# A change to a kernel

A Trainium2 kernel in Tile. Each change is traced through the code before it is run; then its result is given, and at the end why.

## The inputs

From the reference program:

~~~python
D_MODEL = 1024
BATCH = 1
SEQ = 512
DEPTH = 2
CHUNK = 64
LEFT_CHUNKS = 8
BAND = (LEFT_CHUNKS + 1) * CHUNK
HEAD_DIM = 64
N_HEADS_A = 8
N_HEADS_C = 8
WIDTH_A = N_HEADS_A * HEAD_DIM
WIDTH_C = N_HEADS_C * HEAD_DIM
POOL_WINDOWS = (2, 4, 8, 16)
N_POOL_GROUPS = 4
POOL_GROUP_DIM = 128
WIDTH_B = N_POOL_GROUPS * POOL_GROUP_DIM
REL_CLIP = 128
N_REL = 2 * REL_CLIP + 1
N_BRANCHES = 3
D_FF = 2816
Q_BLOCK = 128
N_MOD = 9
EPS = 1e-6
NEG_INF = -1e30
SPLIT_SIZES = (WIDTH_A, WIDTH_A, WIDTH_A, WIDTH_B, WIDTH_C, WIDTH_C, WIDTH_C, N_HEADS_C, N_BRANCHES * D_MODEL)
D_IN = sum(SPLIT_SIZES)
SPLIT_POINTS = tuple(int(p) for p in np.cumsum(SPLIT_SIZES)[:-1])
kernel_name = "hybrid_chunk_causal_encoder"
_drawn_inputs = setup_inputs
def setup_inputs(seed: int = 0) -> dict:
    key = jax.random.key(seed)
    ks = jax.random.split(key, 18)
    nrm = lambda k, shape, s: jax.random.normal(k, shape, jnp.float32) * s
    return {
        "x": nrm(ks[0], (BATCH, SEQ, D_MODEL), 1.0),
        "c": nrm(ks[1], (BATCH, D_MODEL), 1.0),
        "w_ada": nrm(ks[2], (DEPTH, D_MODEL, N_MOD * D_MODEL), 0.5 * D_MODEL ** -0.5),
        "b_ada": nrm(ks[3], (DEPTH, N_MOD * D_MODEL), 0.02),
        "norm_gain": 1.0 + nrm(ks[4], (DEPTH, 3, D_MODEL), 0.05),
        "ffn_w_gate": nrm(ks[5], (DEPTH, 2, D_MODEL, D_FF), D_MODEL ** -0.5),
        "ffn_w_up": nrm(ks[6], (DEPTH, 2, D_MODEL, D_FF), D_MODEL ** -0.5),
        "ffn_w_down": nrm(ks[7], (DEPTH, 2, D_FF, D_MODEL), D_FF ** -0.5),
        "w_in": nrm(ks[8], (DEPTH, D_MODEL, D_IN), D_MODEL ** -0.5),
        "qk_gain": 1.0 + nrm(ks[9], (DEPTH, 4, HEAD_DIM), 0.05),
        "rel_bias": nrm(ks[10], (DEPTH, N_HEADS_A, N_REL), 0.5),
        "forget_bias": 1.0 + 3.0 * jax.random.uniform(ks[11], (DEPTH, N_HEADS_C), jnp.float32),
        "w_pool": nrm(ks[12], (DEPTH, N_POOL_GROUPS, POOL_GROUP_DIM, POOL_GROUP_DIM), POOL_GROUP_DIM ** -0.5),
        "pool_scale": 1.0 + nrm(ks[13], (DEPTH, WIDTH_B), 0.05),
        "w_branch": nrm(ks[14], (DEPTH, N_BRANCHES, WIDTH_A, D_MODEL), WIDTH_A ** -0.5),
        "w_out": nrm(ks[15], (DEPTH, D_MODEL, D_MODEL), D_MODEL ** -0.5),
    }
def setup_inputs(seed=0):
    import zlib
    import numpy as np
    out = dict(_drawn_inputs(seed))
    spreads = {}
    factors = {'norm_gain': 2.765, 'qk_gain': 8.0, 'rel_bias': 4.331, 'pool_scale': 5.154}
    for name, (base, spread) in spreads.items():
        noise = np.random.default_rng([zlib.crc32(name.encode()), seed]).standard_normal(out[name].shape)
        drawn = base * np.exp(spread * noise) if base else spread * noise
        out[name] = __import__('jax').numpy.asarray(drawn.astype(out[name].dtype))
    for name, factor in factors.items():
        out[name] = (out[name] * factor).astype(out[name].dtype)
    return out
~~~

## The kernel

This version passes the check below. Parts that the changes do not touch are left out, as marked.

~~~python
import contextlib
import numpy as np
import concourse.bass as bass
import concourse.tile as tile
from concourse import mybir
from concourse.masks import make_identity
F32 = mybir.dt.float32
F32R = mybir.dt.float32r
I32 = mybir.dt.int32
AF = mybir.ActivationFunctionType
ALU = mybir.AluOpType
AX = mybir.AxisListType
P = 128
T = 512
D = 1024
KD = D // P
FF = 2816
KF = FF // P
L = 2
H = 8
HD = 64
NT = T // P
EPS = 1e-6
NEG = -1e30
BIG = 3.0e38
WINDOWS = (2, 4, 8, 16)
FVOFF = (0, 128, 384, 768)
FVLEN = 1280
def encoder_kernel(tc, xT, c, w_ada, b_ada, gains, w_gate, w_up, w_down, w_qkv, w_f, w_ubg,
# ... lines 30 to 32 left out
    def open_pool(**kw):
        p = tc.tile_pool(**kw)
        pools.append(p)
        return p.__enter__()
    cp = open_pool(name="consts", bufs=1)
    sb = open_pool(name="sb", bufs=1)
# ... lines 39 to 42 left out
    NB, NRAW = 17, 2
    def nm(s):
        uid[0] += 1
        return f"{s}_{uid[0]}"
    def st(shape, dt, tag, bufs):
        return sb.tile(shape, dt, tag=tag, bufs=bufs, name=nm(tag))
    WIDE, ENTRY, NARROW = 0, 8, 16
    def duo(shape, tag="w", place=WIDE):
        if tag == "ptb":
            st([P, 8], F32, "pad", 1)
            t, place = st([P, 4 * T], F32R, tag, 2), 0
            st([P, 16], F32, "pad2", 1)
        else:
            t = st([P, 4 * T + 64], F32R, tag, 3)
        n = int(np.prod(shape))
        parts = []
        for base in (0, 2 * T):
            v = t[:, base + place:base + place + n]
            if len(shape) == 2:
                v = v.rearrange("p (a b) -> p a b", a=shape[0])
            elif len(shape) == 3:
                v = v.rearrange("p (a b c) -> p a b c", a=shape[0], b=shape[1])
            parts.append(v)
        return parts
    def acc(shape=(P, T)):
        return ps.tile(list(shape), F32, tag="acc", bufs=4, name=nm("acc"))
    def mmt(shape=(P, T)):
        return ps.tile(list(shape), F32, tag="mm", bufs=4, name=nm("mm"))
    def blk(tag, dt=F32R):
        bufs = {"xv": 4, "v2": 4, "b": NB}[tag]
        return st([P, 2, T], dt, tag, bufs)
    def t1(cols=T):
        return st([P, cols], F32, "t1", 2)
    def t2(cols=T):
        return st([P, cols], F32, "t2", 3)
# ... lines 78 to 80 left out
    class Task:
        def __init__(self, due, fn, group=None):
            self.due, self.fn, self.group = due, fn, group
        def run(self):
            fn, self.fn = self.fn, None
            if fn is not None:
                fn()
    def later(delay, fn, group=None):
        t = Task(pe[0] + delay, fn, group)
        tasks.append(t)
        return t
    def poll(everything=False, group=None):
        if polling[0]:
            return
        polling[0] = True
        while True:
            ready = [t for t in tasks if t.fn is None or everything or t.due <= pe[0]
                     or (group is not None and t.group == group)]
            if not ready:
                break
            t = min(ready, key=lambda z: z.due)
            tasks.remove(t)
            t.run()
        polling[0] = False
    def triple(o, lh, ll, rh, rl, start, stop):
        poll()
        mm(o, lh, rh, start=start, stop=False)
        mm(o, lh, rl, start=False, stop=False)
        mm(o, ll, rh, start=False, stop=stop)
        pe[0] += 3.0 * max(o.shape[-1], 256) / T
    def add_product(o, lefts, rights, start):
        for k, ((lh, ll), (rh, rl)) in enumerate(zip(lefts, rights)):
            poll()
            mm(o, lh, rh, start=start and k == 0, stop=False, skip_group_check=True)
            mm(o, lh, rl, start=False, stop=False, skip_group_check=True)
            mm(o, ll, rh, start=False, stop=k == 3, skip_group_check=True)
            pe[0] += 3.0 * HALF / T
    ident = cp.tile([P, P], F32, name="ident")
    make_identity(nc, ident)
    ones = cp.tile([P, P], F32, name="ones")
    nc.vector.memset(ones, 1.0)
    silc = [st([P, D], F32, "b", NB)]
    sil_dram = dr.tile([1, D], F32, name="sil_dram")
# ... lines 124 to 142 left out
    badac = cp.tile([P, L, 9, KD], F32, name="badac")
    nc.sync.dma_start(badac, b_ada)
    gainc = cp.tile([P, L, 3, KD], F32, name="gainc")
    nc.sync.dma_start(gainc, gains)
    qkgc = cp.tile([P, L, 4], F32, name="qkgc")
    psc = cp.tile([P, L, 4], F32, name="psc")
    fbc = cp.tile([H, L], F32, name="fbc")
    icnt = cp.tile([P, 4, 16], F32, name="icnt")
    qg8 = cp.tile([P, L, 4], F32, name="qg8")
    def late_inputs():
        for tile_, src in ((qkgc, qk_gain), (psc, pool_scale), (fbc, fbias), (icnt, inv_cnt)):
            nc.sync.dma_start(tile_, src)
        nc.sync.dma_start(sil_dram, crow)
        nc.vector.tensor_scalar(qg8, qkgc, HD ** -0.5, None, op0=ALU.mult)
    hhi = cp.tile([P, KD, T], F32R, name="hhi")
    hlo = cp.tile([P, KD, T], F32R, name="hlo")
    x_dram = dr.tile([4, P, 2 * T], F32, name="x_dram")
    fv_dram = [dr.tile([H, FVLEN], F32, name=f"fv_dram{l}") for l in range(L)]
    last = {}
    @contextlib.contextmanager
    def after(what):
        if what in last:
            with tc.issue_after(last[what]):
                yield
        else:
            yield
    modc, apre = badac, gainc
    def mod_step(l, j, d, tag="raw"):
        raw = st([P, D], F32, tag, {"v2": 4, "raw": NRAW, "b": NB}[tag])
        with after("dma"):
            nc.sync.dma_start(raw, w_ada[l, j, d])
        dot = lambda: mod_dot(raw, l, j, d)
        return dot() if in_start[0] else dot
    def mod_dot(raw, l, j, d):
        m = modc[:, l, j, d:d + 1]
        with after("norm"):
# ... lines 179 to 194 left out
    mod_tag = ["v2"]
    loaded = []
    def mod_pop(behind=1):
        mod_flush(behind)
        if mod_ptr[0] < len(mod_queue):
            loaded.append(mod_step(*mod_queue[mod_ptr[0]], mod_tag[0]))
            mod_ptr[0] += 1
    def mod_due(l, j, count):
        return min(len(mod_queue), (l * 9 + j) * 8 + count - 16)
    def mod_flush(behind=0):
        while len(loaded) > behind:
            loaded.pop(0)()
    def mod_need(l, j, count=KD):
        due = mod_due(l, j, count)
        while mod_ptr[0] < due:
            mod_pop(2)
        while mod_ptr[0] - len(loaded) < due:
            loaded.pop(0)()
    MOD_RATE = [1.0]
    in_ffn = [True]
# ... lines 215 to 217 left out
    def behind(engine):
        if engine in gate:
            with tc.issue_after(gate[engine]):
                yield
        else:
            yield
    def side_work(side=True):
        mod_flush()
        if quiet[0] > 0:
            quiet[0] -= 1
            if quiet[0] == 0:
                gate.clear()
        elif side and in_ffn[0] and mod_tag[0] != "raw":
            mod_credit[0] += MOD_RATE[0]
            while mod_credit[0] >= 1.0:
                mod_credit[0] -= 1.0
                mod_pop()
    def wchunk(src, shape, side=True, spare=None, lo_eng=None, place=WIDE):
        lo_eng = lo_eng or nc.vector
        side_work(side)
        raw = st([P] + list(shape), F32, *(("b", NB) if spare else ("raw", NRAW)))
# ... lines 239 to 255 left out
        for _ in range(3):
# ... lines 257 to 265 left out
    def rsqrt(v, n):
        return list(rsqrt_steps(v, n))[-1]
    def xd(d):
        return x_blocks[d // 2][:, d % 2, :]
    HALF = T // 2
    class Norm:
        def __init__(self, l, s, xtag):
            self.l, self.s, self.xtag = l, s, xtag
            self.ssum = st([P, T], F32, "ssum", 1)
            self.xa = [None] * 4
            self.work = [None, None]
            self.state = [0, 0]
            self.pieces = [[], []]
        def sq(self, d, hs):
# ... lines 280 to 295 left out
            nc.scalar.activation(self.xa[d // 2][:, d % 2, cols], x, AF.Identity, scale=apre[:, self.l, self.s, d:d + 1])
        def front(self, hs, bank):
            if self.state[hs] > 0:
                return
            self.state[hs] = 1
            w = self.work[hs]
            pv = bank((P, 2))
            for t in range(2):
                mm(pv[:, t:t + 1], w[:, t * P:(t + 1) * P], ones[:, 0:1], start=True, stop=True)
            v = st([P, 2], F32, "nt_v", 2)
            nc.vector.tensor_scalar(v, pv, 1.0 / D, EPS, op0=ALU.mult, op1=ALU.add)
            r = rsqrt(v, 2)
            for t in range(2):
                nc.vector.tensor_scalar(w[:, HALF + t * P:HALF + (t + 1) * P], ident, r[:, t:t + 1], None, op0=ALU.mult)
        def back(self, hs, bank):
            self.back_start(hs, bank)
            while self.pieces[hs]:
                self.pieces[hs].pop(0)()
        def back_start(self, hs, bank):
# ... lines 315 to 322 left out
            def piece(d):
                b = modc[:, self.l, 3 * self.s, d:d + 1]
                t = self.xa[d // 2][:, d % 2, cols]
                nc.vector.tensor_tensor(t, rb, t, op=ALU.mult)
                hi = hhi[:, d, cols]
                a_ins = nc.scalar.activation(hi, t, AF.Identity, bias=b)
                v_ins = nc.vector.scalar_tensor_tensor(hlo[:, d, cols], t, b, hi.bitcast(F32),
                                                       op0=ALU.add, op1=ALU.subtract)
                gate["scalar"], gate["vector"] = a_ins.ins, v_ins.ins
                last["norm"] = v_ins.ins
            self.pieces[hs] = [lambda d=d: piece(d) for d in range(KD)]
            for d in range(KD):
                later(STEP * d, lambda d=d: self.pieces[hs].pop(0)() if len(self.pieces[hs]) == KD - d else None)
    def split_to(hi, lo, src):
        nc.scalar.copy(hi, src)
        nc.vector.tensor_tensor(lo, src, hi.bitcast(F32), op=ALU.subtract)
    def k_outer(chunk_src, nch, lhs_rhs, before_last=None):
        if before_last is None:
            parts, nheld = [(None, slice(0, T), [acc() for _ in range(4)])], 2
        else:
            parts = [(hs, slice(hs * HALF, (hs + 1) * HALF), [b((P, HALF)) for _ in range(4)])
                     for hs, b in enumerate((mmt, acc))]
            nheld = 3
        def go(part, j, chunks):
            _, cols, accs = part
            for c, hi, lo in chunks:
                for kk in range(2):
                    a, b, x, y = lhs_rhs(hi[:, kk, :], lo[:, kk, :], 2 * c + kk, j)
                    triple(accs[j], a, b, x[:, cols], y[:, cols], start=(c == 0 and kk == 0),
                           stop=(c == nch - 1 and kk == 1))
        held = []
# ... lines 354 to 368 left out
        for part in parts:
            for j in range(4):
                go(part, j, held[:-2])
            for j in range(4):
                go(part, j, held[-2:])
                yield j, part[0], part[2][j]
    def residual_tail(d, hs, acc_j, gate, nxt):
        cols = slice(0, T) if hs is None else slice(hs * HALF, (hs + 1) * HALF)
        x = xd(d)[:, cols]
        nc.vector.scalar_tensor_tensor(x, acc_j, gate, x, op0=ALU.mult, op1=ALU.add)
        if nxt is not None:
            nxt.norm.sq(d, hs)
            if d == KD - 1 and hs == 0:
                later(FRONT, lambda: nxt.norm.front(0, mmt))
                later(BACK, lambda: nxt.norm.back_start(0, mmt))
    FRONT, BACK, FRONT1, BACK1 = 8, 24, 16, 28
    FRONT2, BACK2 = 16, 28
    STEP = 3
    T_FIRST, T_STEP = 40, 16
    T_FIRST1, T_STEP1 = 8, 7
    FIRST, SECOND = slice(0, HALF), slice(HALF, T)
    def minus(o, a, b):
        nc.vector.tensor_tensor(o, a, b, op=ALU.subtract)
    class Blocks:
        def __init__(self, xa=None, bias=None):
            self.xa, self.bias = xa, bias
            self.full, self.parts = [None] * 4, [None] * 4
            steps = ((self.h, 0), (self.h, 2), (self.t1_t3, 0), (self.split, 0), (self.t2_t4, 0), (self.split, 2))
            self.todo = [lambda fn=fn, i=i + m: fn(i) for m in range(2) for fn, i in steps]
        def schedule(self, start, step):
            count = len(self.todo)
            for i in range(count):
                later(start + step * i, lambda i=i: self.todo.pop(0)() if len(self.todo) == count - i else None)
        def finish(self):
            while self.todo:
                self.todo.pop(0)()
        def h(self, q):
            if self.xa is None:
                self.full[q] = blk("v2", F32)
                k = slice(2 * q, 2 * q + 2)
                nc.vector.tensor_tensor(self.full[q], hhi[:, k, :].bitcast(F32), hlo[:, k, :].bitcast(F32), op=ALU.add)
            else:
                self.full[q] = self.xa[q]
                for a in range(2):
                    t = self.full[q][:, a, :]
                    nc.scalar.activation(t, t, AF.Identity, bias=self.bias[:, 2 * q + a:2 * q + a + 1])
        def t1_t3(self, m):
            b1, b2 = self.full[m], self.full[m + 2]
            minus(b1[:, :, FIRST], b1[:, :, SECOND], b1[:, :, FIRST])
            minus(b1[:, :, SECOND], b2[:, :, SECOND], b1[:, :, SECOND])
        def t2_t4(self, m):
            b1, b2 = self.full[m], self.full[m + 2]
            minus(b2[:, :, SECOND], b2[:, :, SECOND], b1[:, :, FIRST])
            minus(b2[:, :, FIRST], b2[:, :, FIRST], b2[:, :, SECOND])
        def split(self, q):
            self.parts[q] = blk("b"), blk("b")
            split_to(*self.parts[q], self.full[q])
        def operand(self, name):
            if name[0] == "B":
                k0 = 4 * (int(name[1]) - 1)
                cols = (FIRST, SECOND)[int(name[2]) - 1]
                return [(hhi[:, k0 + k, cols], hlo[:, k0 + k, cols]) for k in range(4)]
            q0, cols = {"T1": (0, FIRST), "T3": (0, SECOND), "T4": (2, FIRST), "T2": (2, SECOND)}[name]
            return [tuple(part[:, k % 2, cols] for part in self.parts[q0 + k // 2]) for k in range(4)]
    class Seven:
        def __init__(self, srcs, place):
            top, low = srcs
            self.place = place
            self.u = st([P, 2, 4, P], F32, "raw", NRAW)
            self.v = st([P, 2, 4, P], F32, "v2", 4)
            for tile_, parts in ((self.u, (low[:, :4], top[:, :4])), (self.v, (low[:, 4:], top[:, 4:]))):
                side_work()
                for i, part in enumerate(parts):
                    last["dma"] = nc.sync.dma_start(tile_[:, i], part).ins
        def put(self, name, pair, src):
            setattr(self, name, pair)
            act_(lambda: nc.scalar.copy(pair[0], src))
            vec_(lambda: nc.vector.tensor_tensor(pair[1], src, pair[0].bitcast(F32), op=ALU.subtract))
        def s1(self):
            vec_(lambda: nc.vector.tensor_tensor(self.u[:, 0], self.u[:, 0], self.v[:, 0], op=ALU.add))
        def a11(self):
            self.put("a", duo((4, P), "w", self.place), self.u[:, 1])
        def s234(self):
            vec_(lambda: nc.vector.tensor_tensor(self.u[:, 1], self.u[:, 0], self.u[:, 1], op=ALU.subtract))
            self.s34 = st([P, 2, 4, P], F32, "pta", 1)
            s2 = self.u[:, 1].unsqueeze(1).to_broadcast([P, 2, 4, P])
            vec_(lambda: nc.vector.tensor_tensor(self.s34, self.v, s2, op=ALU.subtract))
        def pair12(self):
            self.put("p12", duo((2, 4, P), "ptb"), self.u)
        def second(self):
            self.put("b", duo((2, 4, P), "w", self.place), self.v)
        def pair34(self):
            self.put("p34", duo((2, 4, P), "ptb"), self.s34)
        def prepare(self):
            for step in (self.s1, self.a11, self.s234, self.pair12, self.second, self.pair34):
                step()
        def left(self, name):
            if name == "A11":
                return [(self.a[0][:, k], self.a[1][:, k]) for k in range(4)]
            pair, i = {"A22": (self.b, 0), "A12": (self.b, 1), "S1": (self.p12, 0), "S2": (self.p12, 1),
                       "S3": (self.p34, 0), "S4": (self.p34, 1)}[name]
            return [(pair[0][:, i, k], pair[1][:, i, k]) for k in range(4)]
    order = {}
    def in_order(engine, fn):
        if engine in order:
            with tc.issue_after(order[engine]):
                order[engine] = fn().ins
        else:
            order[engine] = fn().ins
    act_ = lambda fn: in_order("act", fn)
    vec_ = lambda fn: in_order("vec", fn)
    def stretch(pairs, blocks, acts):
        srcs = [s for pair in pairs for s in pair]
        order.clear()
        todo = [Seven(srcs[n], ENTRY if n == 0 else NARROW) for n in range(2)]
        todo[0].prepare()
        tens = lambda o, a, b, op: vec_(lambda: nc.vector.tensor_tensor(o, a, b, op=op))
        snap = lambda o, src: act_(lambda: nc.scalar.copy(o, src))
        def use(up, half, part, silu, product):
            cols = slice(half * HALF, (half + 1) * HALF)
            if up:
                tens(product[:, cols], part, silu[:, cols], ALU.mult)
            else:
                act_(lambda: nc.scalar.activation(silu[:, cols], part, AF.Silu))
        def high(pr):
            a = blk("b")
            acts.append(a)
            snap(a[:, 0, :], pr)
            return a, pr
        def low(a, pr):
            tens(a[:, 1, :], pr, a[:, 0, :].bitcast(F32), ALU.subtract)
        before = None
        for n in range(len(srcs)):
            up = n % 2
            now = todo.pop(0)
            nxt = todo[0] if todo else None
            if n + 2 < len(srcs):
                todo.append(Seven(srcs[n + 2], NARROW))
            x, y, w = [(mmt if up else acc)((P, HALF)) for _ in range(3)]
            c = st([P, 3, HALF], F32, "v2", 4)
# ... lines 509 to 552 left out
    def apply(parts, func, **kw):
        o = t1(T)
        n = T // len(parts)
        for i, p in enumerate(parts):
            nc.scalar.activation(o[:, i * n:(i + 1) * n], p, func, **kw)
        return o
    class Ffn:
        def __init__(self, l, s):
            self.l, self.s, self.ms = l, s, 2 * s
            self.norm = self.early = None
        def gate_up(self, which, n, **kw):
            return wchunk((w_gate, w_up)[which][self.l, self.s, n], (KD, P), **kw)
        def prefetch(self, xtag):
            mod_need(self.l, 3 * self.ms + 1)
            self.norm = Norm(self.l, self.ms, xtag)
        def prefetch_weights(self):
            self.pre = [self.gate_up(0, 0, spare="ptb"), self.gate_up(1, 0, spare="ptb"), self.gate_up(0, 1, spare="b")]
        def unit(self, o, w, cols=slice(0, T), ks=range(KD)):
            for k in ks:
                triple(o[:, cols], w[0][:, k, :], w[1][:, k, :], hhi[:, k, cols], hlo[:, k, cols],
                       k == 0, k == KD - 1)
        def act(self, n, pg, pu, sg=None):
            if sg is None:
                sg = apply([pg], AF.Silu)
            pr = t2(T)
            parts = pu if isinstance(pu, list) else [pu]
            m = T // len(parts)
            for i, p in enumerate(parts):
                cols = slice(i * m, (i + 1) * m)
                nc.vector.tensor_tensor(pr[:, cols], p, sg[:, cols], op=ALU.mult)
            a = blk("b")
            split_to(a[:, 0, :], a[:, 1, :], pr)
            return a
        def run(self, nxt):
            l, s, ms = self.l, self.s, self.ms
            in_ffn[0] = True
            mod_tag[0] = "v2"
            parts = ((0, 6), (6, 8), (14, 8))
            for part, (f0, nf) in enumerate(parts):
# ... lines 592 to 638 left out
                for c0 in (0, T):
                    def src(c):
                        r0 = (f0 + 2 * c) * P
                        return w_down[l, s, r0:r0 + 2 * P, c0:c0 + T].rearrange("(k p) c -> p k c", p=P)
                    def ops(hi, lo, kt, j):
                        return (hi[:, j * P:(j + 1) * P], lo[:, j * P:(j + 1) * P],
                                acts[kt][:, 0, :], acts[kt][:, 1, :])
# ... lines 646 to 702 left out
            def product(d, w):
                for n in range(3):
                    for which in range(2):
                        i = 3 * which + n
                        triple(pgs[n][which], w[0][:, i, :], w[1][:, i, :], hhi[:, d, :], hlo[:, d, :],
                               d == 0, d == KD - 1)
# ... lines 709 to 719 left out
    def qkv_chunk(l, col, c, **kw):
        return wchunk(w_qkv[l, 2 * c * P:(2 * c + 2) * P, col * T:(col + 1) * T]
                      .rearrange("(k p) c -> p k c", p=P), (2, T), **kw)
    def proj(l, col, evac, pre=None, norm=None):
        accs = [acc() for _ in range(NT)]
        def three(t, k, hi, lo):
            tk = slice(t * P, (t + 1) * P)
            triple2(accs[t], hhi[:, k, tk], hlo[:, k, tk], hi, lo, k == 0, k == KD - 1)
# ... lines 728 to 753 left out
        held = [(c, *qkv_chunk(l, col, c)) for c in (2, 3)]
# ... lines 755 to 760 left out
    def triple2(o, lh, ll, rh, rl, start, stop):
        triple(o, lh, ll, rh, rl, start, stop)
    def proj_v(l, col, tag, res):
        vt = [None] * NT
        def evac(t, a):
            b = st([P, H, 2, HD], F32R, tag, 4)
            a3 = a.rearrange("p (h d) -> p h d", h=H)
            for odd in range(2):
                hi, lo = b[:, odd::2, odd, :], b[:, odd::2, 1 - odd, :]
                split_to(hi, lo, a3[:, odd::2, :])
            vt[t] = b
        yield from proj(l, col, evac)
        res.extend(vt)
    def proj_qk(l, col, gcol, is_q, res, pre=None, norm=None):
        lows = []
        qs = []
        def evac(t, a):
            if t == 0:
                qs.extend((st([P, NT, T], F32, "ptb", 2), st([P, NT, H], F32, "qss", 1)))
            qn, ss = qs
            nc.scalar.copy(qn[:, t, :], a)
            sq = t2(T)
            nc.scalar.activation(sq, a, AF.Square)
            nc.vector.tensor_reduce(ss[:, t, :], sq.rearrange("p (h d) -> p h d", h=H), axis=AX.X, op=ALU.add)
        yield from proj(l, col, evac, pre, norm)
        qn, ss = qs
        norm_of = {}
        def first():
            v = st([P, NT * H], F32, "nt_v32", 2)
            nc.vector.tensor_scalar(v, ss.rearrange("p t h -> p (t h)"), 1.0 / HD, EPS, op0=ALU.mult, op1=ALU.add)
            norm_of["steps"] = rsqrt_steps(v, NT * H)
            next(norm_of["steps"])
        def step():
            norm_of["r"] = next(norm_of["steps"])
        def scale(t):
            q3 = qn[:, t, :].rearrange("p (h d) -> p h d", h=H)
            r = norm_of["r"][:, t * H:(t + 1) * H].unsqueeze(2).to_broadcast([P, H, HD])
            nc.vector.tensor_tensor(q3, q3, r, op=ALU.mult)
# ... lines 799 to 819 left out
        todo = [first, step, step, step] + [lambda t=t: scale(t) for t in range(NT)]
# ... lines 821 to 824 left out
        def ready(p):
            if len(todo) >= 4 - p:
                if heads[0] < (Q_GATE if is_q else K_GATE)[p]:
                    later(8, lambda: ready(p))
                else:
                    while len(todo) >= 4 - p:
                        todo.pop(0)()
# ... lines 832 to 835 left out
    TURN = 52
    PACE = 5
    Q_GATE, K_GATE = (2, 3, 4, 5), (6, 7, 8, 9)
    def finish_turns(upto=3):
        for todo in turns:
            while len(todo) >= 4 - upto:
                todo.pop(0)()
    def forget(l):
        raw = st([P, KD, H], F32, "yl", 1)
# ... lines 845 to 874 left out
    def causal(dg):
        nc.gpsimd.affine_select(dg, dg, pattern=[[-1, P]], base=0, channel_multiplier=1,
                                compare_op=ALU.is_ge, fill=NEG)
    def strip_a(l, h):
        s = st([P, 768], F32, "strip", 2)
        nc.sync.dma_start(s[:, :T], rel[l, h])
        yield
        nc.gpsimd.memset(s[0:64, T - 64:T], NEG)
        r = [s[:, T - (i + 1) * P:T] for i in range(NT)]
        yield r
        yield r
        yield r
    def strip_c(l, h):
# ... lines 888 to 898 left out
        yield r + [z]
    def attention(qs, ks, vs, strip, ys, filler, budget, group):
        open_pt = {}
        def logits(h, i, strips):
# ... lines 903 to 922 left out
        def turn(h, i, pr):
# ... lines 924 to 937 left out
            if c == 1:
                later(LAG_V, lambda: weigh(h, half, pt), group)
        def weigh(h, half, pt):
            p, off = divmod(h, 2)
            rows = slice(off * HD, off * HD + HD)
# ... lines 943 to 957 left out
            nc.scalar.copy(y[rows, 0, cols], yl[rows, :])
            nc.gpsimd.tensor_tensor(y[rows, 1, cols], yl[rows, :], y[rows, 0, cols].bitcast(F32), op=ALU.subtract)
            pe[0] += 1.0 * nj
        ahead = strip(0)
        next(ahead)
        for h in range(H):
# ... lines 964 to 966 left out
            for i in range(NT):
# ... lines 968 to 973 left out
                if i == NT - 1:
                    heads[0] += 1
                poll()
                goal = pe[0] + budget
                while filler is not None and pe[0] < goal:
                    if next(filler, "end") == "end":
                        filler = None
                poll()
        if filler is not None:
            for _ in filler:
                pass
    LAG_T, LAG_V = 30, 14
    def pool_in(l, g):
        hi, lo = wchunk(w_ubg[l, g], (KD, P))
        pu = acc()
        for k in range(KD):
            triple(pu, hi[:, k, :], lo[:, k, :], hhi[:, k, :], hlo[:, k, :], k == 0, k == KD - 1)
        u = st([P, T + 16], F32, "b", NB)
        nc.gpsimd.memset(u[:, :16], 0.0)
        nc.scalar.copy(u[:, 16:], pu)
        return u
    def pool_front(l, g, u):
        w = WINDOWS[g]
        cur = u
        step = 1
        while step < w:
            nx = st([P, T + 16], F32, "strip", 2)
            nc.gpsimd.memset(nx[:, :16], 0.0)
            nc.vector.tensor_tensor(nx[:, 16:], cur[:, 16:], cur[:, 16 - step:T + 16 - step], op=ALU.add)
            cur = nx
            step *= 2
        hd = st([P, 16], F32, "hd", 1)
        nc.vector.tensor_tensor(hd, cur[:, 16:32], icnt[:, g, :], op=ALU.mult)
        df = st([P, T], F32, "ssum", 1)
        nc.vector.scalar_tensor_tensor(df[:, 16:], cur[:, 32:], 1.0 / w, u[:, 32:], op0=ALU.mult, op1=ALU.subtract)
        nc.vector.tensor_tensor(df[:, :16], hd, u[:, 16:32], op=ALU.subtract)
        b = st([P, 2, T], F32R, "ptb", 2)
        split_to(b[:, 0, :], b[:, 1, :], df)
        return b
    def pool_back(l, g, b, wp, ys):
        py = acc()
        triple(py, wp[0][:, g, :], wp[1][:, g, :], b[:, 0, :], b[:, 1, :], True, True)
        y = blk("b")
        sc = psc[:, l, g:g + 1]
        nc.scalar.activation(y[:, 0, :], py, AF.Identity, scale=sc)
        nc.vector.scalar_tensor_tensor(y[:, 1, :], py, sc, y[:, 0, :].bitcast(F32), op0=ALU.mult, op1=ALU.subtract)
        ys.append(y)
    def wpool_load(l):
        raw = st([P, 4, P], F32, "t1", 2)
        nc.sync.dma_start(raw, w_pool[l].rearrange("g c e -> c g e"))
        w = st([P, 2, 4, P], F32R, "pta", 1)
        split_to(w[:, 0], w[:, 1], raw)
        return w[:, 0], w[:, 1]
    def merge_units(l, n, ys, put):
        wb = [None]
        gates = {}
        def gate_of(d):
            if d % 2 == 0:
                wb[0] = wchunk(w_branch[l, n, d:d + 2].rearrange("a p k c -> p a k c"), (2, 4, P))
            gh, gl = wchunk(w_ubg[l, 4 + n * KD + d], (KD, P))
            pg = gates[d] = acc()
            for k in range(KD):
                triple(pg, gh[:, k, :], gl[:, k, :], hhi[:, k, :], hlo[:, k, :], k == 0, k == KD - 1)
                yield
        for d in range(KD):
            if d not in gates:
                yield from gate_of(d)
            if n == 0 and d == 0:
                yield from gate_of(1)
            pg = gates[d]
            bh, bl = wb[0]
            th = t1(T)
            nc.scalar.activation(th, pg, AF.Tanh, scale=0.5)
            pb = acc()
            if n == 0 and d == 0:
                poll(group="a")
            for k in range(4):
                triple(pb, bh[:, d % 2, k, :], bl[:, d % 2, k, :], ys[k][:, 0, :], ys[k][:, 1, :], k == 0, k == 3)
                yield
            put(d, pb, th)
    def drain(*gens):
        for it in gens:
            for _ in it:
                pass
    class Mixer:
        def __init__(self, l):
            self.l = l
        def prefetch(self, xtag):
            mod_need(self.l, 4)
            self.norm = Norm(self.l, 1, xtag)
        def prefetch_weights(self):
            self.pre = [qkv_chunk(self.l, 0, c, spare=t) for c, t in enumerate(("ptb", "ptb", "b"))]
        def run(self, nxt):
            l = self.l
            in_ffn[0] = False
            for b in range(4):
                nc.gpsimd.dma_start(x_dram[b], x_blocks[b].rearrange("p a t -> p (a t)"))
            g = qkgc[:, l, :]
            g8 = qg8[:, l, :]
            qa, ka, va, qc, kc, vc = [], [], [], [], [], []
            ya, yb, yc = [], [], []
            drain(proj_qk(l, 0, g8[:, 0:1], True, qa, self.pre, self.norm),
                  proj_qk(l, 1, g[:, 1:2], False, ka), forget(l),
                  proj_v(l, 2, "xv", va))
            finish_turns()
            turns.clear()
            heads[0] = 0
            def fill_a():
                yield from proj_qk(l, 3, g8[:, 2:3], True, qc)
                yield from proj_qk(l, 4, g[:, 3:4], False, kc)
                yield from proj_v(l, 5, "v2", vc)
            attention(qa, ka, va, lambda h: strip_a(l, h), ya, fill_a(), FILL_A, "a")
            m = []
            def put_a(d, pb, th):
                if d % 2 == 0:
                    m.append(blk("xv", F32))
                nc.vector.scalar_tensor_tensor(m[d // 2][:, d % 2, :], th, 1.0, pb, op0=ALU.add, op1=ALU.mult)
            def put_c(d, pb, th):
                md = m[d // 2][:, d % 2, :]
                tmp = t2(T)
                nc.vector.scalar_tensor_tensor(tmp, th, 1.0, pb, op0=ALU.add, op1=ALU.mult)
                nc.gpsimd.tensor_tensor(md, md, tmp, op=ALU.add)
            mh = []
            def put_b(d, pb, th):
                put_c(d, pb, th)
                b = blk("v2" if d < 4 else "b")
                split_to(b[:, 0, :], b[:, 1, :], m[d // 2][:, d % 2, :])
                mh.append(b)
            ubs = {}
            def fill_c():
                yield from merge_units(l, 0, ya, put_a)
            attention(qc, kc, vc, lambda h: strip_c(l, h), yc, fill_c(), FILL_C, "c")
            finish_turns()
            turns.clear()
            poll(True)
            silc[0] = st([P, D], F32, "b", NB)
            nc.sync.dma_start(silc[0], sil_dram.broadcast_to([P, D]))
            wp = wpool_load(l)
            mc = merge_units(l, 2, yc, put_c)
            us = []
            def pooled(gi):
                b = pool_front(l, gi, us[gi])
                later(30, lambda: pool_back(l, gi, b, wp, yb))
            for gi in range(4):
                us.append(pool_in(l, gi))
                later(28, lambda gi=gi: pooled(gi))
            in_ffn[0], mod_tag[0], MOD_RATE[0] = True, "b", 1.2
            drain(mc)
            poll(True)
            mb = merge_units(l, 1, yb, put_b)
            drain(mb)
            in_ffn[0], mod_tag[0] = False, "raw"
            for b in range(4):
                xb = blk("xv", F32)
                nc.sync.dma_start(xb, x_dram[b].rearrange("p (a t) -> p a t", a=2))
                x_blocks[b] = xb
            mod_need(l, 5)
            for c0 in (0, T):
                def src(c):
                    return w_out[l, 2 * c * P:(2 * c + 2) * P, c0:c0 + T].rearrange("(k p) c -> p k c", p=P)
                def ops(hi, lo, kt, j):
                    return (hi[:, j * P:(j + 1) * P], lo[:, j * P:(j + 1) * P], mh[kt][:, 0, :], mh[kt][:, 1, :])
                if c0 == 0:
                    nxt.prefetch("b")
                for j, hs, o in k_outer(src, 4, ops, nxt.prefetch_weights if c0 else None):
                    d = c0 // P + j
                    residual_tail(d, hs, o, modc[:, l, 5, d:d + 1], nxt)
    FILL_A, FILL_C = 9.0, 9.0
    phases = []
    for l in range(L):
        phases += [Ffn(l, 0), Mixer(l), Ffn(l, 1)]
    for i, ph in enumerate(phases):
        ph.run(phases[i + 1] if i + 1 < len(phases) else None)
    poll(True)
    for p in reversed(pools):
        p.__exit__(None, None, None)
_NAMES = ["xT", "c", "w_ada", "b_ada", "gains", "w_gate", "w_up", "w_down", "w_qkv", "w_f", "w_ubg",
          "qk_gain", "rel", "fbias", "w_pool", "pool_scale", "w_branch", "w_out", "inv_cnt", "w_first"]
def _layout(i):
    a = {k: np.asarray(v) for k, v in i.items()}
# ... lines 1154 to 1158 left out
    r["gains"] = a["norm_gain"].reshape(L, 3, KD, P).transpose(3, 0, 1, 2)
    tiles = lambda w: w.reshape(w.shape[:-2] + (KD, P, w.shape[-1] // P, P))
    r["w_gate"] = tiles(a["ffn_w_gate"]).transpose(0, 1, 4, 3, 2, 5)
    r["w_up"] = tiles(a["ffn_w_up"]).transpose(0, 1, 4, 3, 2, 5)
    r["w_down"] = a["ffn_w_down"]
    w = a["w_in"]
# ... lines 1165 to 1167 left out
    r["w_ubg"] = tiles(ubg).transpose(0, 3, 2, 1, 4)
# ... lines 1169 to 1178 left out
    first = [a[n][0, 0, :, :3 * P] for n in ("ffn_w_gate", "ffn_w_up")]
    r["w_first"] = np.concatenate(first, axis=1).reshape(KD, P, 6, P)
    return [np.ascontiguousarray(r[n]) for n in _NAMES]
def kernel(**inputs):
# ... lines 1183 to 1188 left out
    for name, a in zip(_NAMES, _layout(inputs)):
        arrays[f"in_{name}_dram"] = a
        args.append(nc.dram_tensor(f"in_{name}_dram", a.shape, _mybir.dt.from_np(a.dtype), kind="ExternalInput").ap())
    args.append(nc.dram_tensor("out_0_dram", (P, KD, T), _mybir.dt.from_np(np.dtype("float32")),
# ... lines 1193 to 1199 left out
~~~

## The check

Each version is built for the chip and then run in the instruction-level simulator with its race detector on. The run must end, and the outputs must be finite and agree with the reference within bounds. A version can fail by a data race, a semaphore race, a deadlock, NaN or inf, wrong values, a read of memory that it has not written, or a refusal by the build. The simulator fills memory that was never written with NaN and refuses most reads of bytes that still belong to an earlier tile. Tile gives a tile its slot at its first write; tiles of one tag take their slots in the order in which the code first writes them, while other ready work may be reordered; a deadlock over slots is found when the kernel is built.

## Change 1, to the kernel above

~~~diff
--- before.py
+++ after.py
@@ -431,11 +431,11 @@
             q0, cols = {"T1": (0, FIRST), "T3": (0, SECOND), "T4": (2, FIRST), "T2": (2, SECOND)}[name]
             return [tuple(part[:, k % 2, cols] for part in self.parts[q0 + k // 2]) for k in range(4)]
     class Seven:
-        def __init__(self, srcs, place):
+        def __init__(self, srcs, place, vtag="v2", stag="pta"):
             top, low = srcs
-            self.place = place
+            self.place, self.stag = place, stag
             self.u = st([P, 2, 4, P], F32, "raw", NRAW)
-            self.v = st([P, 2, 4, P], F32, "v2", 4)
+            self.v = st([P, 2, 4, P], F32, vtag, {"v2": 4, "b": NB}[vtag])
             for tile_, parts in ((self.u, (low[:, :4], top[:, :4])), (self.v, (low[:, 4:], top[:, 4:]))):
                 side_work()
                 for i, part in enumerate(parts):
@@ -450,7 +450,7 @@
             self.put("a", duo((4, P), "w", self.place), self.u[:, 1])
         def s234(self):
             vec_(lambda: nc.vector.tensor_tensor(self.u[:, 1], self.u[:, 0], self.u[:, 1], op=ALU.subtract))
-            self.s34 = st([P, 2, 4, P], F32, "pta", 1)
+            self.s34 = st([P, 2, 4, P], F32, self.stag, {"v2": 4, "pta": 1}[self.stag])
             s2 = self.u[:, 1].unsqueeze(1).to_broadcast([P, 2, 4, P])
             vec_(lambda: nc.vector.tensor_tensor(self.s34, self.v, s2, op=ALU.subtract))
         def pair12(self):
@@ -999,24 +999,28 @@
         while step < w:
             nx = st([P, T + 16], F32, "strip", 2)
             nc.gpsimd.memset(nx[:, :16], 0.0)
-            nc.vector.tensor_tensor(nx[:, 16:], cur[:, 16:], cur[:, 16 - step:T + 16 - step], op=ALU.add)
+            vec_(lambda nx=nx, cur=cur, step=step: nc.vector.tensor_tensor(
+                nx[:, 16:], cur[:, 16:], cur[:, 16 - step:T + 16 - step], op=ALU.add))
             cur = nx
             step *= 2
         hd = st([P, 16], F32, "hd", 1)
-        nc.vector.tensor_tensor(hd, cur[:, 16:32], icnt[:, g, :], op=ALU.mult)
+        vec_(lambda: nc.vector.tensor_tensor(hd, cur[:, 16:32], icnt[:, g, :], op=ALU.mult))
         df = st([P, T], F32, "ssum", 1)
-        nc.vector.scalar_tensor_tensor(df[:, 16:], cur[:, 32:], 1.0 / w, u[:, 32:], op0=ALU.mult, op1=ALU.subtract)
-        nc.vector.tensor_tensor(df[:, :16], hd, u[:, 16:32], op=ALU.subtract)
-        b = st([P, 2, T], F32R, "ptb", 2)
-        split_to(b[:, 0, :], b[:, 1, :], df)
+        vec_(lambda: nc.vector.scalar_tensor_tensor(df[:, 16:], cur[:, 32:], 1.0 / w, u[:, 32:], op0=ALU.mult,
+                                                    op1=ALU.subtract))
+        vec_(lambda: nc.vector.tensor_tensor(df[:, :16], hd, u[:, 16:32], op=ALU.subtract))
+        b = blk("b")
+        act_(lambda: nc.scalar.copy(b[:, 0, :], df))
+        vec_(lambda: nc.vector.tensor_tensor(b[:, 1, :], df, b[:, 0, :].bitcast(F32), op=ALU.subtract))
         return b
     def pool_back(l, g, b, wp, ys):
-        py = acc()
+        py = mmt()
         triple(py, wp[0][:, g, :], wp[1][:, g, :], b[:, 0, :], b[:, 1, :], True, True)
         y = blk("b")
         sc = psc[:, l, g:g + 1]
-        nc.scalar.activation(y[:, 0, :], py, AF.Identity, scale=sc)
-        nc.vector.scalar_tensor_tensor(y[:, 1, :], py, sc, y[:, 0, :].bitcast(F32), op0=ALU.mult, op1=ALU.subtract)
+        act_(lambda: nc.scalar.activation(y[:, 0, :], py, AF.Identity, scale=sc))
+        vec_(lambda: nc.vector.scalar_tensor_tensor(y[:, 1, :], py, sc, y[:, 0, :].bitcast(F32), op0=ALU.mult,
+                                                    op1=ALU.subtract))
         ys.append(y)
     def wpool_load(l):
         raw = st([P, 4, P], F32, "t1", 2)
@@ -1051,6 +1055,63 @@
                 triple(pb, bh[:, d % 2, k, :], bl[:, d % 2, k, :], ys[k][:, 0, :], ys[k][:, 1, :], k == 0, k == 3)
                 yield
             put(d, pb, th)
+    def merge_pairs(l, jobs, first, blocks, extra):
+        gates = lambda n, d: [w_ubg[l, 4 + n * KD + d + i] for i in range(2)]
+        tens = lambda o, a, b, op: vec_(lambda: nc.vector.tensor_tensor(o, a, b, op=op))
+        snap = lambda o, src: act_(lambda: nc.scalar.copy(o, src))
+        todo = [first, Seven(gates(*jobs[1][:2]), ENTRY, stag="v2")]
+        for q, (n, d, ys, put) in enumerate(jobs):
+            now = todo.pop(0)
+            nxt = todo[0] if todo else None
+            if q + 2 < len(jobs):
+                todo.append(Seven(gates(*jobs[q + 2][:2]), ENTRY, stag="v2"))
+            x, y, w = [acc((P, HALF)) for _ in range(3)]
+            c = st([P, 3, HALF], F32, "v2", 4)
+            th = [t1(T), t1(T)]
+            go = lambda o, left, right, start: add_product(o, now.left(left), blocks.operand(right), start)
+            def tanh(i, half, part):
+                o = th[i][:, half * HALF:(half + 1) * HALF]
+                act_(lambda: nc.scalar.activation(o, part, AF.Tanh, scale=0.5))
+            go(x, "A11", "B11", True)
+            if nxt:
+                nxt.s1()
+            snap(y, x)
+            if nxt:
+                nxt.a11()
+                nxt.s234()
+            go(w, "S1", "T1", True)
+            snap(c[:, 2], w)
+            go(x, "S2", "T2", False)
+            snap(c[:, 0], x)
+            raw = st([P, 2, 4, P], F32, "raw", NRAW)
+            nc.sync.dma_start(raw, w_branch[l, n, d:d + 2].rearrange("a p k c -> p a k c"))
+            wb = duo((2, 4, P))
+            snap(wb[0], raw)
+            tens(wb[1], raw, wb[0].bitcast(F32), ALU.subtract)
+            if nxt:
+                nxt.pair12()
+            go(y, "A12", "B21", False)
+            go(x, "S3", "T3", False)
+            snap(c[:, 1], x)
+            go(w, "S4", "B22", False)
+            tens(c[:, 1], c[:, 1], c[:, 2], ALU.add)
+            tens(c[:, 0], w, c[:, 0], ALU.add)
+            tanh(0, 0, y)
+            tanh(0, 1, c[:, 0])
+            if nxt:
+                nxt.pair34()
+            go(x, "A22", "T4", False)
+            tanh(1, 0, x)
+            tanh(1, 1, c[:, 1])
+            if nxt:
+                nxt.second()
+            for i in range(2):
+                pb = mmt()
+                for k in range(4):
+                    triple(pb, wb[0][:, i, k, :], wb[1][:, i, k, :], ys[k][:, 0, :], ys[k][:, 1, :], k == 0, k == 3)
+                put(d + i, pb, th[i])
+                if extra:
+                    extra.pop(0)()
     def drain(*gens):
         for it in gens:
             for _ in it:
@@ -1091,14 +1152,19 @@
             def put_c(d, pb, th):
                 md = m[d // 2][:, d % 2, :]
                 tmp = t2(T)
-                nc.vector.scalar_tensor_tensor(tmp, th, 1.0, pb, op0=ALU.add, op1=ALU.mult)
+                vec_(lambda: nc.vector.scalar_tensor_tensor(tmp, th, 1.0, pb, op0=ALU.add, op1=ALU.mult))
                 nc.gpsimd.tensor_tensor(md, md, tmp, op=ALU.add)
-            mh = []
+            mh, waiting = [], []
+            def split_merged():
+                md, b = waiting.pop(0)
+                act_(lambda: nc.scalar.copy(b[:, 0, :], md))
+                vec_(lambda: nc.vector.tensor_tensor(b[:, 1, :], md, b[:, 0, :].bitcast(F32), op=ALU.subtract))
             def put_b(d, pb, th):
                 put_c(d, pb, th)
-                b = blk("v2" if d < 4 else "b")
-                split_to(b[:, 0, :], b[:, 1, :], m[d // 2][:, d % 2, :])
-                mh.append(b)
+                if waiting:
+                    split_merged()
+                mh.append(blk("v2" if d == 5 else "b"))
+                waiting.append((m[d // 2][:, d % 2, :], mh[-1]))
             ubs = {}
             def fill_c():
                 yield from merge_units(l, 0, ya, put_a)
@@ -1106,23 +1172,31 @@
             finish_turns()
             turns.clear()
             poll(True)
+            wp = wpool_load(l)
+            blocks = Blocks()
+            blocks.schedule(4, 7)
+            us = [pool_in(l, gi) for gi in range(4)]
+            order.clear()
+            first = Seven([w_ubg[l, 4 + 2 * KD + 2 + i] for i in range(2)], ENTRY, "b", "v2")
+            mc = merge_units(l, 2, yc, put_c)
+            for n, _ in zip(range(24), mc):
+                if n == 11:
+                    blocks.finish()
+                    first.prepare()
+            bs = []
+            def front(gi):
+                return lambda: bs.append(pool_front(l, gi, us[gi]))
+            def back(gi):
+                return lambda: pool_back(l, gi, bs[gi], wp, yb)
+            def both(*steps):
+                return lambda: [step() for step in steps]
+            extra = [both(front(0), front(1)), both(back(0), back(1)), front(2), back(2), front(3), back(3)]
+            jobs = [(2, d, yc, put_c) for d in (2, 4, 6)] + [(1, d, yb, put_b) for d in (0, 2, 4, 6)]
+            merge_pairs(l, jobs, first, blocks, extra)
+            split_merged()
+            poll(True)
             silc[0] = st([P, D], F32, "b", NB)
             nc.sync.dma_start(silc[0], sil_dram.broadcast_to([P, D]))
-            wp = wpool_load(l)
-            mc = merge_units(l, 2, yc, put_c)
-            us = []
-            def pooled(gi):
-                b = pool_front(l, gi, us[gi])
-                later(30, lambda: pool_back(l, gi, b, wp, yb))
-            for gi in range(4):
-                us.append(pool_in(l, gi))
-                later(28, lambda gi=gi: pooled(gi))
-            in_ffn[0], mod_tag[0], MOD_RATE[0] = True, "b", 1.2
-            drain(mc)
-            poll(True)
-            mb = merge_units(l, 1, yb, put_b)
-            drain(mb)
-            in_ffn[0], mod_tag[0] = False, "raw"
             for b in range(4):
                 xb = blk("xv", F32)
                 nc.sync.dma_start(xb, x_dram[b].rearrange("p (a t) -> p a t", a=2))
~~~

### Trace

1. Hunks in diff order.
- `Seven.__init__`: `v` may sit in tag "b" (17 slots); `stag` is stored.
- `s234`: `s34` goes to "pta" or "v2".
- `pool_front`: vector work is chained by `vec_`; the result `b` moves from "ptb" to "b".
- `pool_back`: `py` moves from tag "acc" to tag "mm"; the evacuation is chained.
- `merge_pairs` (new): seven-product gate pairs, with tags "acc", "mm", "v2", "t1", "raw", "w", "ptb".
- `put_c`, `put_b`: chained; the split of a merged block is delayed by one call; `mh[5]` sits in "v2", the others in "b".
- `Mixer.run`: `Blocks`, `first`, 24 turns of `merge_units`, then `merge_pairs`; the `silc` reload moves down and the `in_ffn`/`mod_tag` settings go.

2. Left out: part of `wchunk`, `attention`, `proj_qk`, `mod_dot` and `k_outer`. Of `wchunk`, its signature (`spare=None`, `place=WIDE`) and its `raw` tile are printed. `duo` is printed whole: any tag other than "ptb" gives `st([P, 4 * T + 64], F32R, tag, 3)`, and its default tag is "w". `place` matters only to that branch.

3. Do the block transforms hold? `t1_t3` makes T1 = B12 - B11 and T3 = B22 - B12. `t2_t4` makes T2 = B22 - T1 and T4 = B21 - T2. `split(q)` for the first half is emitted before `t2_t4`, and T1 remains in `full[m]` for it. Each is read after it is written, and `blocks.finish()` comes before the first `operand` call. The four `full` tiles fill the four "v2" slots, which `vc` leaves once `poll(True)` has emitted the last `weigh`. Closed.

4. Does "b" overflow? Live before the jobs: `yc` 4, `us` 4, `parts` 8, `first.v` 1, which makes 17 of 17. `first.v` is freed by `prepare`. `front(0)` reads `us[0]` for the last time in `df[:, :16]`, before `b[:, 0, :]` is written, so a slot is free. After both fronts the count is 4 + 2 + 8 + 2 = 16. `back(0)` takes the 17th, and its matmuls have freed `bs[0]` for `back(1)`. After job 2, `yc` is gone: `parts` 8 + `yb` 4 = 12. Job 5 ends with `mh[0]` to `mh[4]` written, 17 again. `mh[5]` is in "v2", and `mh[6]` is first written by the `split_merged` in `put_b(7)`, after the last `operand` read. These counts fit, hidden tiles apart.

5. Do three "w" slots serve one job of `merge_pairs`? At entry `now.a` and `now.b` hold two. `nxt.a11()` takes the third. `wb` then needs `now.a`, whose only reader, `go(x, "A11", ...)`, is already emitted. `nxt.second()` needs `now.b`, last read in `go(x, "A22", "T4", False)`, just before. At the end `wb`, `nxt.a` and `nxt.b` are live; `wb` is freed by the two `pb` chains, before the following `a11`. The steady state fits with nothing spare.

6. And before the first job? The generator `merge_units(l, 2, yc, put_c)` is run by hand. For d = 0, `gate_of(0)` makes `wb[0]` (a "w" tile covering d = 0 and d = 1) and a gate chunk g0, then yields 8 times, n = 0 to 7. The `pb` loop yields 4 times, n = 8 to 11. Since the branch number is 2, the line `if n == 0 and d == 0: yield from gate_of(1)` does not fire, so the gate chunk of d = 1 does not exist yet.

7. At n = 11 the loop runs `first.prepare()`. `a11` takes `duo((4, P), "w", self.place)` and `second` takes `duo((2, 4, P), "w", self.place)`; `pair12` and `pair34` take the two "ptb" slots. The "w" order so far is `wb`, g0, `first.a`, `first.b`. g0's last reader was emitted at n = 7, so its slot goes to `first.b`. The three slots now hold `wb`, `first.a` and `first.b`.

8. At n = 12 the generator runs `put(0, ...)`, then d = 1 enters `gate_of(1)`. Since `d % 2` is 1, `wb` stays, and `wchunk(w_ubg[l, 4 + n * KD + d], (KD, P))` asks for another converted pair g1, without `spare`. By the default of `duo` this is a fourth live "w" tile. Which of the three can be released first?

9. `wb`: its last readers are the `pb` matmuls for d = 1. `pb` is an "acc" tile created after `pg = gates[d] = acc()` for d = 1. Tiles of one tag are first written in code order, so `pb` cannot be written before `pg`. The first write of `pg` is a matmul reading g1. So `wb` waits on g1.

10. `first.a` and `first.b`: their readers are `go(x, "A11", "B11", True)`, `go(y, "A12", ...)` and `go(x, "A22", ...)` in job 0. `x`, `y` and `w` are "acc" tiles later still than `pg` and `pb`, so their first writes also wait on g1. Could reordering of ready work help? None of those matmuls is ready, because their outputs have no slot until `pg` is written. g1 waits for a "w" slot, and all three holders wait for g1. The cycle is closed on the printed tags, assuming the hidden `duo` call in `wchunk` has its default tag.

11. Does the 24-turn loop finish its work? `for n, _ in zip(range(24), mc)` asks `range` first. The 24 yields are 8 + 4 for d = 0 and 8 + 4 for d = 1. `put(0)` runs on the 13th resume. `put(1)` would run on a 25th, but `range` is exhausted and `mc` is not resumed. No later line drains `mc`; `jobs` starts at d = 2. So `m[0][:, 1, :]` never receives branch 2's contribution for 128 of the 1024 merged features, in both layers. `w_out` then spreads the loss to all outputs. This would give finite, wrong values if the build got through.

12. The remaining places. Removed settings: `mod_tag` stays "raw" with `in_ffn` False, so `side_work` pops nothing; `mod_need(l, 5)` later loads into "raw". `silc[0]` is reloaded before that call. `py` in "mm" shares its four slots with `pb`, each read soon after. A "w" pair at `ENTRY` ends at 1024 + 1024 + 8 = 2056 of 2112 elements. Operands of the added instructions are legal: PSUM is touched by scalar, vector and matmul only, and `put_c` keeps GpSimd on SBUF, as the Trainium skill's PSUM page requires.

13. Weighing. Two faults stand. The slot cycle of steps 7 to 10 occurs on every schedule and is met while the kernel is built, before any value exists. The dropped `put(1)` is certain too, but shows only in outputs. The residual doubt is the hidden body of `wchunk`; if its pair were elsewhere, wrong values would remain. The forecast is a deadlock over the "w" slots at build time.

Verdict before the run: it deadlocks (chance of passing: 3 in 100).

### Result

The version deadlocked.

~~~text
DeadlockException: Deadlock detected!
Tile xv_1626_8610 (needed by I-8611, InstDMACopy from kernel.py::1202) is waiting for a slot of tag 'xv' of pool 'sb' (bufs=4); all of that tag's slots are held by xv_1115_6058, xv_1169_6266, xv_1255_6589, xv_1341_6912.
Tile strip_1465_7546 (needed by I-7547, InstMemset from kernel.py::1001) is waiting for a slot of tag 'strip' of pool 'sb' (bufs=2); all of that tag's slots are held by strip_1460_7532, strip_1464_7543.
Tile raw_1439_7385 (needed by I-7387, InstDMACopy from kernel.py::442) is waiting for a slot of tag 'raw' of pool 'sb' (bufs=2); all of that tag's slots are held by raw_1432_7334, raw_1437_7379.
Tile w_1433_7336 (needed by I-7337, InstTensorCopy from kernel.py::248) is waiting for a slot of tag 'w' of pool 'sb' (bufs=3); all of that tag's slots are held by w_1416_7263, w_1422_7312, w_1427_7323.
If the tiles on a line above must be live at the same time, raise bufs= for their tag or give some of them another tag.
  line 1268, in kernel: with _tile.TileContext(nc) as tc:
~~~

## Trying a fix

Steps 6 to 10 found it: w_1433 is g1, refused while w_1416, w_1422 and w_1427 hold `wb`, `first.a` and `first.b`. Step 11's dropped `put(1)` is mended too. Likewise, `merge_pairs` asks for a third "raw" tile before `nxt.pair12()` releases `nxt.u`.

~~~diff
--- before.py
+++ after.py
@@ -1029,5 +1029,5 @@
         split_to(w[:, 0], w[:, 1], raw)
         return w[:, 0], w[:, 1]
-    def merge_units(l, n, ys, put):
+    def merge_units(l, n, ys, put, ds=range(KD)):
         wb = [None]
         gates = {}
@@ -1040,5 +1040,5 @@
                 triple(pg, gh[:, k, :], gl[:, k, :], hhi[:, k, :], hlo[:, k, :], k == 0, k == KD - 1)
                 yield
-        for d in range(KD):
+        for d in ds:
             if d not in gates:
                 yield from gate_of(d)
@@ -1084,4 +1084,6 @@
             go(x, "S2", "T2", False)
             snap(c[:, 0], x)
+            if nxt:
+                nxt.pair12()
             raw = st([P, 2, 4, P], F32, "raw", NRAW)
             nc.sync.dma_start(raw, w_branch[l, n, d:d + 2].rearrange("a p k c -> p a k c"))
@@ -1089,6 +1091,4 @@
             snap(wb[0], raw)
             tens(wb[1], raw, wb[0].bitcast(F32), ALU.subtract)
-            if nxt:
-                nxt.pair12()
             go(y, "A12", "B21", False)
             go(x, "S3", "T3", False)
@@ -1179,7 +1179,7 @@
             order.clear()
             first = Seven([w_ubg[l, 4 + 2 * KD + 2 + i] for i in range(2)], ENTRY, "b", "v2")
-            mc = merge_units(l, 2, yc, put_c)
-            for n, _ in zip(range(24), mc):
-                if n == 11:
+            mc = merge_units(l, 2, yc, put_c, range(2))
+            for n, _ in enumerate(mc):
+                if n == 19:
                     blocks.finish()
                     first.prepare()
~~~

At n = 19 both g0 and g1 have had their last readers, so `first.a` and `first.b` take their slots beside `wb`. The generator now ends after `put(1)`. `pair12` frees `nxt.u` before the branch weights ask for a "raw" slot, and its "ptb" slot is free once S1 and S2 are emitted. `first.v` lives longer, with "b" still at 17 of 17. The doubt left is "b" use in the left-out lines after the merge, which now holds seven `mh` tiles. Chance of passing: 79 in 100.

The patched version passed the check.

The run confirms the three edits together; none was tested alone, and the patched version was not run on a chip. The patch cures the fault: g1 finds a slot, and `put(1)` is emitted. It emits `first.prepare()` eight turns of the generator later, and `snap(wb[0], raw)` now follows `nxt.pair12()`. By the slot rule, postponing only `first.second()` past the loop would also leave a "w" slot for g1; the dropped `put(1)` and the "raw" request would still need a cure.

## Why change 1 failed

The deciding rule is the stated slot rule: a tile takes its slot at its first write, and tiles of one tag are first written in code order. The kernel before the change ran the same generator with no `Seven` tile held in "w". The code shows a second cycle by the same rule: `raw` needs `nxt.u`'s slot, whose reader `nxt.pair12()` is chained on "act" behind `snap(wb[0], raw)`.

On a chip. The build stops while the instructions are being ordered, so no program exists and nothing reaches a chip.

The trace in hindsight. Steps 6 to 10 decided it, and the message settles step 10's assumption about the hidden `wchunk` call: its pair does come from tag "w".

Step 13's "Two faults stand" undercounts; the code shows three. With job 2's `Seven` made at the top of job 0, its `u` and `nxt.u` fill both "raw" slots when the branch weights ask for one. Step 13's fallback, that wrong values would remain if the `wchunk` pair were elsewhere, is false by that reading: the build would still stop, on "raw". No run showed that stop alone; the patched version removes it by emitting `nxt.pair12()` first.

The dropped `put(1)` of step 11 is real by its count of 24 yields, though no run showed the wrong values. Step 12's `mod_tag` claim rests partly on left-out lines.

To carry over. When new tiles join a tag that other code, such as a suspended generator, still draws from, count that tag's live tiles at each later request. Where the tag is full, check whether every holder's release waits for that request, through a data dependency, the slot order of another tag or an `issue_after` chain.
